# Full-width products in the delta-rule inverse levels, and a limit on the paged K/V row gathers in flight

A Trainium2 kernel in raw Bass, reviewed for correctness before it was run.

## The reference

~~~python
import math
import jax
import jax.numpy as jnp
from jax import lax
import numpy as np
D_MODEL = 1024
BATCH = 1
SEQ = 2048
DEPTH = 1
DEC_BATCH = 8
DEC_SEQ = 1
PAST_LEN = 8192
PAGE_SIZE = 128
HEAD_DIM = 128
MIX_WIDTH = D_MODEL
GDN_HEADS = (MIX_WIDTH // 2) // HEAD_DIM
GDN_DK = HEAD_DIM
GDN_DV = HEAD_DIM
GDN_CONV = 4
GDN_CHUNK = 64
GDN_QK = GDN_HEADS * GDN_DK
GDN_V = GDN_HEADS * GDN_DV
GDN_CONV_CH = 2 * GDN_QK + GDN_V
DSA_HEADS = (MIX_WIDTH - GDN_V) // HEAD_DIM
DSA_KV_HEADS = 2
DSA_GROUP = DSA_HEADS // DSA_KV_HEADS
DSA_Q = DSA_HEADS * HEAD_DIM
DSA_KV = DSA_KV_HEADS * HEAD_DIM
IDX_HEADS = 8
IDX_DIM = 64
INDEX_W_SCALE = (IDX_HEADS * IDX_DIM) ** -0.5
TOPK_MAX = 256
Q_BLOCK = 128
NUM_BUCKETS = 32
MAX_DISTANCE = 128
D_FF = 2816
FFN_CONV = 3
EPS = 1e-6
_SPLIT_SIZES = (GDN_CONV_CH, GDN_V, GDN_HEADS, GDN_HEADS, DSA_Q, DSA_KV, DSA_KV, IDX_HEADS * IDX_DIM, IDX_DIM, IDX_HEADS)
D_IN = sum(_SPLIT_SIZES)
SPLIT_POINTS = tuple(int(p) for p in np.cumsum(_SPLIT_SIZES)[:-1])
kernel_name = 'hybrid_gdn_dsa_convffn_step'
def rms_norm(x, gain):
    xf = x.astype(jnp.float32)
    y = xf * lax.rsqrt(jnp.mean(xf * xf, axis=-1, keepdims=True) + EPS)
    return (y * gain.astype(jnp.float32)).astype(x.dtype)
def l2_normalize(x):
    xf = x.astype(jnp.float32)
    return xf * lax.rsqrt(jnp.sum(xf * xf, axis=-1, keepdims=True) + EPS)
def causal_dwconv(x, buf, w):
    width = w.shape[0]
    t = x.shape[1]
    xx = jnp.concatenate([buf.astype(x.dtype), x], axis=1)
    y = xx[:, 0:t, :] * w[0]
    for j in range(1, width):
        y = y + xx[:, j:j + t, :] * w[j]
    return y, xx[:, xx.shape[1] - (width - 1):, :]
def t5_bucket(rel):
    n = jnp.maximum(rel, 0)
    max_exact = NUM_BUCKETS // 2
    nf = jnp.maximum(n, 1).astype(jnp.float32)
    large = max_exact + (jnp.log(nf / max_exact) / math.log(MAX_DISTANCE / max_exact)
                         * (NUM_BUCKETS - max_exact)).astype(jnp.int32)
    large = jnp.minimum(large, NUM_BUCKETS - 1)
    return jnp.where(n < max_exact, n, large)
def gated_delta_chunked(q, k, v, g, beta, s0):
    bsz, t, nh, dk = q.shape
    dv = v.shape[-1]
    c = GDN_CHUNK
    pad = (-t) % c
    tp = t + pad
    n = tp // c
    def chunks(a):
        a = jnp.pad(a, [(0, 0), (0, pad)] + [(0, 0)] * (a.ndim - 2))
        a = a.reshape((bsz, n, c) + a.shape[2:])
        return jnp.moveaxis(a, 3, 1)
    q, k, v, g, beta = (chunks(a) for a in (q, k, v, g, beta))
    gc = jnp.cumsum(g, axis=-1)
    lower = jnp.tril(jnp.ones((c, c), dtype=bool))
    strict = jnp.tril(jnp.ones((c, c), dtype=bool), -1)
    diff = gc[..., :, None] - gc[..., None, :]
    decay = jnp.where(lower, jnp.exp(jnp.where(lower, diff, 0.0)), 0.0)
    kb = k * beta[..., None]
    a_mat = jnp.where(strict, jnp.einsum('bhnid,bhnjd->bhnij', kb, k) * decay, 0.0)
    eye = jnp.eye(c, dtype=q.dtype)
    rhs = jnp.concatenate([v * beta[..., None], kb * jnp.exp(gc)[..., None]], axis=-1)
    sol = lax.linalg.triangular_solve(a_mat + eye, rhs, left_side=True, lower=True, unit_diagonal=True)
    u, w = sol[..., :dv], sol[..., dv:]
    qk = jnp.einsum('bhnid,bhnjd->bhnij', q, k) * decay
    q_dec = q * jnp.exp(gc)[..., None]
    k_dec = k * jnp.exp(gc[..., -1:] - gc)[..., None]
    g_last = jnp.exp(gc[..., -1])
    def step(s, xs):
        q_c, k_c, u_c, w_c, qk_c, gl_c = xs
        v_new = u_c - jnp.einsum('bhck,bhkv->bhcv', w_c, s)
        o = jnp.einsum('bhck,bhkv->bhcv', q_c, s) + jnp.einsum('bhij,bhjv->bhiv', qk_c, v_new)
        s = s * gl_c[..., None, None] + jnp.einsum('bhck,bhcv->bhkv', k_c, v_new)
        return s, o
    xs = tuple(jnp.moveaxis(a, 2, 0) for a in (q_dec, k_dec, u, w, qk, g_last))
    s, o = lax.scan(step, s0, xs)
    o = jnp.transpose(o, (1, 0, 3, 2, 4)).reshape(bsz, tp, nh, dv)[:, :t]
    return o, s
def gdn_branch(qkv, z, a, b, conv_buf, s0, conv_w, a_log, dt_bias, out_gain):
    bsz, t, _ = qkv.shape
    c, new_buf = causal_dwconv(qkv, conv_buf, conv_w)
    c = jax.nn.silu(c)
    q, k, v = jnp.split(c, [GDN_QK, 2 * GDN_QK], axis=-1)
    q = l2_normalize(q.reshape(bsz, t, GDN_HEADS, GDN_DK)) * (GDN_DK ** -0.5)
    k = l2_normalize(k.reshape(bsz, t, GDN_HEADS, GDN_DK))
    v = v.reshape(bsz, t, GDN_HEADS, GDN_DV).astype(jnp.float32)
    g = -jnp.exp(a_log.astype(jnp.float32)) * jax.nn.softplus(a.astype(jnp.float32) + dt_bias.astype(jnp.float32))
    beta = jax.nn.sigmoid(b.astype(jnp.float32))
    o, s = gated_delta_chunked(q, k, v, g, beta, s0.astype(jnp.float32))
    o = rms_norm(o, out_gain) * jax.nn.silu(z.reshape(bsz, t, GDN_HEADS, GDN_DV).astype(jnp.float32))
    return o.reshape(bsz, t, GDN_V).astype(qkv.dtype), new_buf, s.astype(qkv.dtype)
def gather_rows(rows, idx):
    return jax.vmap(lambda r, i: r[i])(rows, idx)
def paged_gather(pool, page_table, new_rows, sel):
    past_len = page_table.shape[1] * PAGE_SIZE
    li = jnp.minimum(sel, past_len - 1)
    page = jax.vmap(lambda pt, p: pt[p])(page_table, li // PAGE_SIZE)
    from_pool = pool[page * PAGE_SIZE + li % PAGE_SIZE]
    from_new = gather_rows(new_rows, jnp.clip(sel - past_len, 0, new_rows.shape[1] - 1))
    is_past = (sel < past_len).reshape(sel.shape + (1,) * (new_rows.ndim - 2))
    return jnp.where(is_past, from_pool.astype(new_rows.dtype), from_new)
def dsa_attend(q_pos, q, iq, iw, ik_all, gather_kv, n_sel, rel_bias):
    bsz, tq = q.shape[:2]
    k_pos = jnp.arange(ik_all.shape[1], dtype=jnp.int32)
    rel = jax.nn.relu(jnp.einsum('bthd,bsd->bths', iq, ik_all).astype(jnp.float32))
    score = jnp.einsum('bths,bth->bts', rel, iw.astype(jnp.float32))
    score = jnp.where(k_pos[None, None, :] <= q_pos[None, :, None], score, -jnp.inf)
    _, sel = lax.top_k(score, n_sel)
    k_sel, v_sel = gather_kv(sel)
    qg = q.reshape(bsz, tq, DSA_KV_HEADS, DSA_GROUP, HEAD_DIM)
    logits = jnp.einsum('btkgd,btskd->btkgs', qg, k_sel).astype(jnp.float32) * (HEAD_DIM ** -0.5)
    bias = rel_bias[t5_bucket(q_pos[None, :, None] - sel)]
    bias = bias.reshape(bsz, tq, n_sel, DSA_KV_HEADS, DSA_GROUP).transpose(0, 1, 3, 4, 2)
    logits = logits + bias.astype(jnp.float32)
    valid = (sel <= q_pos[None, :, None])[:, :, None, None, :]
    p = jax.nn.softmax(jnp.where(valid, logits, -jnp.inf), axis=-1)
    o = jnp.einsum('btkgs,btskd->btkgd', p.astype(v_sel.dtype), v_sel)
    return o.reshape(bsz, tq, DSA_Q)
def over_query_blocks(fn, q_pos, *arrs):
    bsz, t = arrs[0].shape[:2]
    if t <= Q_BLOCK or t % Q_BLOCK:
        return fn(q_pos, *arrs)
    nb = t // Q_BLOCK
    def split(a):
        return jnp.moveaxis(a.reshape((a.shape[0], nb, Q_BLOCK) + a.shape[2:]), 1, 0)
    out = lax.map(lambda xs: fn(*xs), (q_pos.reshape(nb, Q_BLOCK),) + tuple(split(a) for a in arrs))
    return jnp.moveaxis(out, 0, 1).reshape((bsz, t) + out.shape[3:])
def setup_inputs(seed: int = 0) -> dict:
    key = jax.random.key(seed)
    ks = jax.random.split(key, 24)
    f32 = jnp.float32
    n_pages = PAST_LEN // PAGE_SIZE
    n_used = DEC_BATCH * n_pages
    n_pool = (n_used * 5) // 4
    def nrm(k, shape, scale=1.0):
        return jax.random.normal(k, shape, f32) * scale
    def gain(k, shape):
        return 1.0 + 0.02 * jax.random.normal(k, shape, f32)
    dt = jnp.exp(jax.random.uniform(ks[14], (DEPTH, GDN_HEADS), f32, math.log(1e-3), math.log(1e-1)))
    return {
        'x_prompt': nrm(ks[0], (BATCH, SEQ, D_MODEL)),
        'x_sample': nrm(ks[1], (DEC_BATCH, DEC_SEQ, D_MODEL)),
        'cache_k': nrm(ks[2], (DEPTH, n_pool, PAGE_SIZE, DSA_KV_HEADS, HEAD_DIM)),
        'cache_v': nrm(ks[3], (DEPTH, n_pool, PAGE_SIZE, DSA_KV_HEADS, HEAD_DIM)),
        'cache_idx_k': nrm(ks[4], (DEPTH, n_pool, PAGE_SIZE, IDX_DIM)),
        'state_gdn': nrm(ks[5], (DEPTH, DEC_BATCH, GDN_HEADS, GDN_DK, GDN_DV), 0.1),
        'state_gdn_conv': nrm(ks[6], (DEPTH, DEC_BATCH, GDN_CONV - 1, GDN_CONV_CH)),
        'state_ffn_conv': nrm(ks[7], (DEPTH, DEC_BATCH, FFN_CONV - 1, 2 * D_FF)),
        'page_table': jax.random.permutation(ks[8], n_pool)[:n_used].reshape(DEC_BATCH, n_pages).astype(jnp.int32),
        'rel_bias': nrm(ks[9], (NUM_BUCKETS, DSA_HEADS), 0.5),
        'norm_mix': gain(ks[10], (DEPTH, D_MODEL)),
        'w_in': nrm(ks[11], (DEPTH, D_MODEL, D_IN), D_MODEL ** -0.5),
        'gdn_conv_w': nrm(ks[12], (DEPTH, GDN_CONV, GDN_CONV_CH), GDN_CONV ** -0.5),
        'gdn_a_log': jnp.log(jax.random.uniform(ks[13], (DEPTH, GDN_HEADS), f32, 1.0, 16.0)),
        'gdn_dt_bias': dt + jnp.log(-jnp.expm1(-dt)),
        'gdn_out_norm': gain(ks[15], (DEPTH, GDN_DV)),
        'q_norm': gain(ks[16], (DEPTH, HEAD_DIM)),
        'k_norm': gain(ks[17], (DEPTH, HEAD_DIM)),
        'w_out': nrm(ks[18], (DEPTH, MIX_WIDTH, D_MODEL), MIX_WIDTH ** -0.5),
        'norm_ffn': gain(ks[19], (DEPTH, D_MODEL)),
        'w_up': nrm(ks[20], (DEPTH, D_MODEL, 2 * D_FF), D_MODEL ** -0.5),
        'ffn_conv_w': nrm(ks[21], (DEPTH, FFN_CONV, 2 * D_FF), FFN_CONV ** -0.5),
        'ffn_conv_b': nrm(ks[22], (DEPTH, 2 * D_FF), 0.02),
        'w_down': nrm(ks[23], (DEPTH, D_FF, D_MODEL), D_FF ** -0.5),
    }
def reference(x_prompt, x_sample, cache_k, cache_v, cache_idx_k, state_gdn, state_gdn_conv, state_ffn_conv,
              page_table, rel_bias, norm_mix, w_in, gdn_conv_w, gdn_a_log, gdn_dt_bias, gdn_out_norm,
              q_norm, k_norm, w_out, norm_ffn, w_up, ffn_conv_w, ffn_conv_b, w_down):
    def layer(l, x, gdn_buf, gdn_s, ffn_buf, dsa_fn):
        bsz, t, _ = x.shape
        h = rms_norm(x, norm_mix[l])
        proj = jnp.einsum('btd,de->bte', h, w_in[l])
        qkv, z, a, b, dq, dk, dv, iq, ik, iw = jnp.split(proj, SPLIT_POINTS, axis=-1)
        o_gdn, gdn_buf, gdn_s = gdn_branch(qkv, z, a, b, gdn_buf, gdn_s, gdn_conv_w[l], gdn_a_log[l],
                                           gdn_dt_bias[l], gdn_out_norm[l])
        q = rms_norm(dq.reshape(bsz, t, DSA_HEADS, HEAD_DIM), q_norm[l])
        k = rms_norm(dk.reshape(bsz, t, DSA_KV_HEADS, HEAD_DIM), k_norm[l])
        v = dv.reshape(bsz, t, DSA_KV_HEADS, HEAD_DIM)
        iq = iq.reshape(bsz, t, IDX_HEADS, IDX_DIM)
        iw = iw * INDEX_W_SCALE
        o_dsa = dsa_fn(l, q, k, v, iq, ik, iw)
        mixed = jnp.concatenate([o_gdn, o_dsa.astype(o_gdn.dtype)], axis=-1)
        x = x + jnp.einsum('bte,ed->btd', mixed, w_out[l])
        h = rms_norm(x, norm_ffn[l])
        u, ffn_buf = causal_dwconv(jnp.einsum('btd,df->btf', h, w_up[l]), ffn_buf, ffn_conv_w[l])
        gate, up = jnp.split(u + ffn_conv_b[l], 2, axis=-1)
        x = x + jnp.einsum('btf,fd->btd', jax.nn.silu(gate) * up, w_down[l])
        return x, (k, v, ik, gdn_s, gdn_buf, ffn_buf)
    def run_group(x, gdn_bufs, gdn_states, ffn_bufs, dsa_fn):
        outs = []
        for l in range(DEPTH):
            x, new = layer(l, x, gdn_bufs[l], gdn_states[l], ffn_bufs[l], dsa_fn)
            outs.append(new)
        return x, [jnp.stack(col) for col in zip(*outs)]
    def dsa_prompt(l, q, k, v, iq, ik, iw):
        t = q.shape[1]
        n_sel = min(TOPK_MAX, t // 4)
        pos = jnp.arange(t, dtype=jnp.int32)
        gather = lambda sel: (gather_rows(k, sel), gather_rows(v, sel))
        fn = lambda qp, qb, iqb, iwb: dsa_attend(qp, qb, iqb, iwb, ik, gather, n_sel, rel_bias)
        return over_query_blocks(fn, pos, q, iq, iw)
    def dsa_sample(l, q, k, v, iq, ik, iw):
        db, t = q.shape[:2]
        past_len = page_table.shape[1] * PAGE_SIZE
        n_sel = min(TOPK_MAX, (past_len + t) // 4)
        pos = past_len + jnp.arange(t, dtype=jnp.int32)
        ik_past = cache_idx_k[l][page_table].reshape(db, past_len, IDX_DIM)
        ik_all = jnp.concatenate([ik_past.astype(ik.dtype), ik], axis=1)
        pool_k = cache_k[l].reshape(-1, DSA_KV_HEADS, HEAD_DIM)
        pool_v = cache_v[l].reshape(-1, DSA_KV_HEADS, HEAD_DIM)
        gather = lambda sel: (paged_gather(pool_k, page_table, k, sel), paged_gather(pool_v, page_table, v, sel))
        fn = lambda qp, qb, iqb, iwb: dsa_attend(qp, qb, iqb, iwb, ik_all, gather, n_sel, rel_bias)
        return over_query_blocks(fn, pos, q, iq, iw)
    bp = x_prompt.shape[0]
    zg = jnp.zeros((bp, GDN_CONV - 1, GDN_CONV_CH), x_prompt.dtype)
    zs = jnp.zeros((bp, GDN_HEADS, GDN_DK, GDN_DV), x_prompt.dtype)
    zf = jnp.zeros((bp, FFN_CONV - 1, 2 * D_FF), x_prompt.dtype)
    y_prompt, (p_k, p_v, p_idx_k, p_gdn, p_gdn_conv, p_ffn_conv) = run_group(
        x_prompt, [zg] * DEPTH, [zs] * DEPTH, [zf] * DEPTH, dsa_prompt)
    y_sample, (s_k, s_v, s_idx_k, s_gdn, s_gdn_conv, s_ffn_conv) = run_group(
        x_sample, state_gdn_conv, state_gdn, state_ffn_conv, dsa_sample)
    return (y_prompt, y_sample, p_k, p_v, p_idx_k, p_gdn, p_gdn_conv, p_ffn_conv,
            s_k, s_v, s_idx_k, s_gdn, s_gdn_conv, s_ffn_conv)
_drawn_inputs = setup_inputs
def setup_inputs(seed=0):
    import zlib
    import numpy as np
    out = dict(_drawn_inputs(seed))
    spreads = {}
    factors = {'gdn_out_norm': 6.801,
     'q_norm': 8.0,
     'k_norm': 2.88,
     'norm_ffn': 2.784,
     'ffn_conv_b': 4.188,
     'rel_bias': 2.837}
    for name, (base, spread) in spreads.items():
        noise = np.random.default_rng([zlib.crc32(name.encode()), seed]).standard_normal(out[name].shape)
        drawn = base * np.exp(spread * noise) if base else spread * noise
        out[name] = jnp.asarray(drawn.astype(out[name].dtype))
    for name, factor in factors.items():
        out[name] = (out[name] * factor).astype(out[name].dtype)
    return out
~~~

## The kernel before

This version passed the check below.

Parts that the change does not touch are left out, as marked.

~~~python
from contextlib import ExitStack, contextmanager
import itertools
import math
import numpy as np
import concourse.bass as bass
from concourse import mybir
F32 = mybir.dt.float32
F32R = mybir.dt.float32r
BF16 = mybir.dt.bfloat16
I32 = mybir.dt.int32
U32 = mybir.dt.uint32
ALU = mybir.AluOpType
ACT = mybir.ActivationFunctionType
AX = mybir.AxisListType
ds = bass.ds
P = 128
SEQ, DEC, D = 2048, 8, 1024
KD = D // P
NT = SEQ // P
TILES = NT + 1
COLS = TILES * P
TOK = SEQ + DEC
HD = 128
GH = 4
QH, KVH = 4, 2
GROUP = QH // KVH
IH, ID = 8, 64
CONV_CH = 3 * GH * HD
C_Z = CONV_CH
C_AB = C_Z + GH * HD
C_Q = C_AB + 2 * GH
C_K = C_Q + QH * HD
C_V = C_K + KVH * HD
C_IQ = C_V + KVH * HD
C_IK = C_IQ + IH * ID
C_IW = C_IK + ID
D_IN = C_IW + IH
SMALL = 2 * GH + ID + IH
GROUPS = SEQ // 512
FF = 2816
NF = FF // P
CONVW = CONV_CH // P
NSEL = 256
PAST, PAGE = 8192, 128
NPAGE = PAST // PAGE
KCOL = NPAGE + 1
NPOOL = DEC * NPAGE * 5 // 4
EPS = 1e-6
BIG = 3.4028234663852886e38
NEG = -1.0e30
INDEX_SCALE = (IH * ID) ** -0.5
SCALE = HD ** -0.5
BUCKETS = 32
# ... lines 54 to 76 left out
class Ctx:
    def __init__(self, nc, stack, name):
        self.nc, self.stack, self.name, self.all = nc, stack, name, []
    def sb(self, name, shape, dt=F32):
        return self.stack.enter_context(self.nc.sbuf_tensor(f"{self.name}_{name}", shape, dt))
    def ps(self, name, shape, dt=F32):
        return self.stack.enter_context(self.nc.psum_tensor(f"{self.name}_p_{name}", shape, dt))
    def sem(self, name):
        s = self.stack.enter_context(self.nc.semaphore(f"{self.name}_{name}"))
# ... lines 86 to 150 left out
def project(nc, K, x_prompt, x_sample, norm_mix, w_in, k_norm, outs):
    RING = 4
    with phase(nc, "proj") as (c, stack):
# ... lines 154 to 252 left out
        def _(dve):
# ... lines 254 to 256 left out
            for i in range(TILES + 7):
# ... lines 258 to 289 left out
                if t is not None:
                    cols, out = slice(t * P, (t + 1) * P), p_k
                    dve.wait_ge(s_k_turn, t + 1)
                    if t < NT:
                        dve.tensor_copy(K.ik2[:, cols], out[:, KVH, :]).then_inc(s_k_high, 1)
                        dve.tensor_copy(K.kt[:, :, cols], out[:, 0:KVH, :])
                        dve.wait_ge(s_k_high, t + 1)
                        dve.tensor_tensor(K.ik2[ID:, cols], out[ID:, KVH, :], K.ik2[ID:, cols].bitcast(F32), ALU.subtract)\
                           .then_inc(s_k_out, 1)
                    else:
# ... lines 300 to 337 left out
def channels(nc, K, w_in, conv_w, conv_state, outs):
    WIDTH, BANKS = 412, 3
    ORDER = (4, 0, 1, 2, 3)
    NG = len(ORDER)
    cols_of = lambda idx: slice(ORDER[idx] * WIDTH, min((ORDER[idx] + 1) * WIDTH, TOK))
    IQS = IH // 2
    PLAIN = CONVW // 3
    PER = 3 + 2
    CHUNKS = IQS + PLAIN * PER
    FROM = IQS * NG
# ... lines 348 to 353 left out
    BEGIN = 10
    share = lambda u, k: ((u - BEGIN) * KD + k) / ((CHUNKS * NG - BEGIN) * KD)
    plain = lambda g: slice(g * WIDTH, min((g + 1) * WIDTH, TOK))
    with phase(nc, "chan") as (c, stack):
# ... lines 358 to 368 left out
        s_held, s_iqst = c.sems("held"), c.sems("iqst", IQS)
        s_mm, s_high, s_lo, s_evac, s_hist, s_conv, s_silu = (c.sem(n) for n in ("mm", "high", "lo", "evac", "hist", "conv", "silu"))
        s_old, s_kept, s_tail = (c.sem(n) for n in ("old", "kept", "tail"))
        s_w, s_st = K.s_w_chan, c.sems("st")
# ... lines 373 to 517 left out
        def _(dve):
# ... lines 519 to 536 left out
            for u in range(FROM):
# ... lines 538 to 541 left out
                dve.wait_ge(s_high, u + 1)
                dve.tensor_tensor(pre[1][:, at:at + keep].bitcast(F32R), p_g[u % BANKS][:, 0:keep], pre[0][:, at:at + keep], ALU.subtract)\
                   .then_inc(s_lo, 1)
            for m in range(IQS):
# ... lines 546 to 558 left out
LEVELS = 7
# ... lines 560 to 566 left out
PAIRS = DEC // 2
SIDE = 16
QUARTERS = 4
def mix(nc, K, x_prompt, x_sample, w_out, norm_ffn):
    with phase(nc, "mix") as (c, stack):
# ... lines 572 to 589 left out
        LAST = NT // 2
# ... lines 591 to 677 left out
        def _(dve):
            def lower(j, b, n=P):
                dve.wait_ge(s_mh[b], 4 + j + 1)
                dve.tensor_tensor(ml[b][:, :, 0:n], m[b][:, :, 0:n], mh[b][:, :, 0:n].bitcast(F32), ALU.subtract).then_inc(s_ml[b], 1)
            def norm(j, b):
                dve.wait_ge(s_x[b], 4 + j * 16 + 16)
# ... lines 684 to 696 left out
            dve.wait_ge(s_mh[0], 4 + 1)
            dve.tensor_tensor(ml[0][:, :, :], K.m_first[:, :, :], mh[0][:, :, :].bitcast(F32), ALU.subtract).then_inc(s_ml[0], 1)
            for k in range(KD):
                dve.wait_ge(s_wh, 4 + k + 1)
                dve.tensor_tensor(wl[:, k, :], slab(k), wh[:, k, :].bitcast(F32), ALU.subtract).then_inc(s_wl, 1)
            lower(0, 1)
            dve.wait_ge(s_gain, 4 + 16)
# ... lines 704 to 717 left out
def ffn_up(nc, K, w_up, conv_w, conv_b, conv_state, outs):
    PAST = DEC * 2
    WIDTH = 412
    ORDER = (4, 0, 1, 2, 3)
    cols_of = lambda g: slice(g * WIDTH, min((g + 1) * WIDTH, TOK))
    with phase(nc, "up") as (c, stack):
# ... lines 724 to 735 left out
        S = {n: c.sem(n) for n in ("parth partl slab zero tturn taps mm free hist step silu res state").split()}
# ... lines 737 to 850 left out
        def _(pool):
            with pool.Fori(0, NF) as n:
                for s in range(2):
                    pool.wait_ge(s_wh[s], 4 + n + 1)
                    pool.tensor_tensor(wl[s][:, :, :], w[s][:, :, :], wh[s][:, :, :].bitcast(F32), ALU.subtract).then_inc(s_wl[s], 1)
        @block.vector
        def _(dve):
            def lower(u):
                cols = cols_of(ORDER[u])
                dve.wait_ge(S["parth"], 4 + u + 1)
                dve.tensor_tensor(K.hl[:, :, cols], K.h_full[:, :, cols], K.ht[:, :, cols].bitcast(F32), ALU.subtract)\
                   .then_inc(S["partl"], 1)
            for s in range(2):
# ... lines 864 to 897 left out
def ffn_down(nc, K, w_down, outs):
    with phase(nc, "down") as (c, stack):
        H = D // 2
        CH = NF // 2
        TG = 4
        WIDE = TG * P
        NGRP = NT // TG
        PER = NT + 1
        RING, BANKS = 3, 8
        LAST = 2 * NGRP * CH
# ... lines 908 to 962 left out
        def _(act):
# ... lines 964 to 968 left out
            def weights(o, k):
# ... lines 970 to 976 left out
                act.activation(wh[:, 2 * k:2 * k + 2, :], src, ACT.Copy).then_inc(s_wh, 1)
            def high(t):
                act.wait_ge(s_a[t % RING], (t // RING + 1) * 16)
                if t >= RING:
# ... lines 981 to 985 left out
            for k in range(CH):
                weights(0, k)
                high(step_of(0, 0, k))
                if k == 0:
                    act.wait_ge(s_sa, 16)
# ... lines 991 to 995 left out
            for t in range(step_of(0, 1, 0), LAST):
                high(t)
                k = t - step_of(0, NGRP - 1, 3)
                if 0 <= k < CH:
                    weights(1, k)
        @block.gpsimd
        def _(pool):
            for t in range(LAST):
                pool.wait_ge(s_ah, t + 1)
                if t >= RING:
                    pool.wait_ge(s_mm, t - RING + 1)
                pool.tensor_tensor(al[t % RING][:, :, :], a[t % RING][:, :, :], ah[t % RING][:, :, :].bitcast(F32), ALU.subtract)\
                    .then_inc(s_al, 1)
                if t == 0:
                    pool.wait_ge(s_sah, 1)
                    pool.tensor_tensor(sal[:, :, :], sa[:, :, :], sah[:, :, :].bitcast(F32), ALU.subtract).then_inc(s_sal, 1)
        @block.tensor
        def _(pe):
# ... lines 1014 to 1038 left out
        def _(dve):
            def low(o, k):
                dve.wait_ge(s_wh, o * CH + k + 1)
                src = w_next[:, 2 * k:2 * k + 2, :] if o else w[k % RING][:, :, :]
                dve.tensor_tensor(wl[:, 2 * k:2 * k + 2, :], src, wh[:, 2 * k:2 * k + 2, :].bitcast(F32), ALU.subtract).then_inc(s_wl, 1)
            def add(o, g):
                dve.wait_ge(s_mm, step_of(o, g, CH - 1) + 1)
# ... lines 1046 to 1049 left out
            for k in range(CH):
                low(0, k)
            for g in range(NGRP - 1):
                add(0, g)
            for k in range(CH - 3):
                low(1, k)
            add(0, NGRP - 1)
            for k in range(CH - 3, CH):
                low(1, k)
            for g in range(NGRP):
                add(1, g)
PAIRED = NT // 2
class Select:
    RING = 3
# ... lines 1064 to 1085 left out
    def nth(self, t):
        return t - 2 * self.pairs[0]
    cols = staticmethod(lambda t, kc: slice(kc * 512, min(kc * 512 + 512, (t + 1) * P)))
    w_score = staticmethod(lambda t, kc: 0.2 + 0.55 * (min(kc * 512 + 512, (t + 1) * P) - kc * 512) / 512)
    w_step = staticmethod(lambda p: 1.0 + 2.3 * (2 * p + 1) / 16)
    w_mask = staticmethod(lambda t: 1.0 + 12.7 * (t + 1) / 16)
    def total(self):
        score = sum(self.w_score(t, kc) for _, _, t in self.tiles() for _, kc in self.units(t))
# ... lines 1094 to 1102 left out
    def sync(self, sp):
        S = self.S
# ... lines 1105 to 1121 left out
    def tensor(self, pe):
        S = self.S
# ... lines 1124 to 1139 left out
    def scalar(self, act):
        S = self.S
# ... lines 1142 to 1160 left out
    def vector(self, dve):
        K, S = self.K, self.S
# ... lines 1163 to 1254 left out
class Attention:
    RING, LAG, DEEP = 3, 2, 3
    W_S, W_T, W_E = 1.2, 1.2, 1.6
    def __init__(self, c, K, tiles):
# ... lines 1259 to 1276 left out
        self.s_q, self.s_left, self.s_st = c.sems("a_q"), c.sems("a_left"), c.sems("a_st")
    tile_of = staticmethod(lambda n: divmod(n, QH))
    def width(self, t):
        return (self.tiles[t] + 1) * P
# ... lines 1281 to 1300 left out
    def sync(self, sp, keys):
        K, S = self.K, self.S
# ... lines 1303 to 1342 left out
    def tensor(self, pe):
        K, S = self.K, self.S
# ... lines 1345 to 1417 left out
    def scalar(self, act):
        K, S = self.K, self.S
# ... lines 1420 to 1486 left out
    def vector(self, dve):
        K, S = self.K, self.S
# ... lines 1489 to 1520 left out
    def gpsimd(self, pool):
        S = self.S
# ... lines 1523 to 1541 left out
class Delta:
    N = NT
    HW = [P, GH, P]
    W_SUMS, W_ROWS, W_TURN_K, W_TURN_V, W_BACK, W_GRAM, W_SYS = 1.6, 2.4, 2.0, 2.0, 2.0, 2.4, 3.5
    W_YV, W_PROD, W_WT, W_VNEW, W_KVO, W_NORM, W_OUT = 1.7, 2.4, 1.8, 2.6, 3.2, 2.2, 1.8
    def __init__(self, c, K, out_gain, state_out):
        self.c, self.K, self.out_gain, self.state_out = c, K, out_gain, state_out
        two = lambda name, shape: [c.sb(f"{name}{b}", shape) for b in range(2)]
        HW = self.HW
        self.raw, self.z = K.rule_raw, two("z", HW)
        self.kwd, self.kn, self.vb = two("kwd", [P, 2 * GH, P]), two("kn", HW), two("vb", HW)
        self.er, self.et, self.el = two("er", HW), two("et", HW), two("el", HW)
        self.at, self.atm, self.x, self.xt = two("at", HW), two("atm", HW), two("x", HW), two("xt", HW)
        self.y = [two(f"y{i}", HW) for i in range(2)]
        self.st = c.sb("st", [P, 2, 24])
        self.gain = c.sb("gain", [P, 1])
        self.A, self.B = ([c.ps(f"{n}{b}", HW) for b in range(2)] for n in "AB")
        self.S = {n: c.sem(n) for n in ("gain zero gb sq ss sums root row er dif dec eup qd turnk kn kwd turnv vb back kh gram sys syst at "
                                        "first blank mask yv ycopy prod upd wt wtc vnew vnc kv kvo state osq mean oroot on outt res step").split()}
        self.s_raw, self.s_z, self.s_st = K.s_raw, c.sems("ldz"), c.sems("st")
        self.steps = 0
    def total(self, pairs):
        early = self.W_SUMS + self.W_ROWS + self.W_TURN_K + self.W_TURN_V + self.W_BACK + self.W_GRAM + self.W_SYS
        late = self.W_WT + self.W_VNEW + self.W_KVO + self.W_NORM + self.W_OUT
        return 2 * len(pairs) * (early + (LEVELS - 1) * (self.W_YV + self.W_PROD) + late)
    even = staticmethod(lambda t, l: t.rearrange("p (n s b) -> p n s b", s=2, b=1 << l)[:, :, 0, :])
    odd = staticmethod(lambda t, l: t.rearrange("p (n s b) -> p n s b", s=2, b=1 << l)[:, :, 1, :])
    evens = staticmethod(lambda t, l: t.rearrange("p h (n s b) -> p (h n) s b", s=2, b=1 << l)[:, :, 0, :])
    odds = staticmethod(lambda t, l: t.rearrange("p h (n s b) -> p (h n) s b", s=2, b=1 << l)[:, :, 1, :])
    halves = staticmethod(lambda t, l: t.rearrange("p (n b) -> p n b", b=1 << l))
    sums_in = staticmethod(lambda t: t[:, :, :].rearrange("p h n -> p (h n)").rearrange("p (i n) -> p i n", n=64))
    low = staticmethod(lambda t: t[:, :, :].rearrange("p h n -> p (h n)")[:, 0:256])
    high = staticmethod(lambda t: t[:, :, :].rearrange("p h n -> p (h n)")[:, 256:512])
    wide = staticmethod(lambda m: m.unsqueeze(1).broadcast_to([P, GH, P]))
    col = staticmethod(lambda t: t.unsqueeze(2).broadcast_to([P, GH, P]))
    def turn(self, j, l, b):
        return (j * (LEVELS - 1) + l - 1) * 2 + b
    def load_raw(self, sp, n):
        load_raw(sp, self.K, n)
    def load_z(self, sp, n):
        sp.dma_start(self.z[n % 2][:, :, :], self.K.d_z[:, :, n * P:(n + 1) * P].rearrange("m p n -> p m n")).then_inc(self.s_z[n % 2], 16)
    def sync(self, sp, side, pairs, ahead):
        S, N = self.S, self.N
        if 0 in pairs:
            sp.dma_start(self.gain[:, :], self.out_gain).then_inc(S["gain"], 16)
        for j in pairs:
            side.spend(2 * (self.W_SUMS + self.W_ROWS + self.W_TURN_K + self.W_TURN_V + self.W_BACK + self.W_GRAM))
            if j == 0:
                for b in range(2):
                    self.load_z(sp, b)
            for b in range(2):
# ... lines 1593 to 1615 left out
    def tensor(self, pe, side, pairs):
        K, S, A, B = self.K, self.S, self.A, self.B
        for j in pairs:
# ... lines 1619 to 1670 left out
                side.spend(self.W_SYS)
            for l in range(1, LEVELS):
                for b in range(2):
                    m = self.turn(j, l, b)
                    pe.wait_ge(S["mask"], m + 1)
                    if l == 1:
                        pe.wait_ge(S["first"], j * 2 + b + 1)
                    else:
                        pe.wait_ge(S["upd"], m - 1)
                    for h in range(GH):
                        last = pe.matmul(A[b][:, h, :], self.atm[b][:, h, :], self.x[b][:, h, :], start=True, stop=True)
                    last.then_inc(S["yv"], 1)
                    side.spend(self.W_YV)
                for b in range(2):
                    m = self.turn(j, l, b)
                    pe.wait_ge(S["ycopy"], m + 1)
                    for h in range(GH):
                        if l < LEVELS - 1:
                            pe.matmul(self.halves(self.low(B[b])[:, h * 64:h * 64 + 64], l), self.xt[b][:, h, :],
                                      self.even(self.y[l % 2][b][:, h, :], l), start=True, stop=True)
                    for h in range(GH):
                        last = pe.matmul(self.halves(self.high(B[b])[:, h * 64:h * 64 + 64], l),
                                         self.y[l % 2][b][:, h, :], self.odd(self.xt[b][:, h, :], l), start=True, stop=True)
                    last.then_inc(S["prod"], 1)
                    side.spend(self.W_PROD)
            for b in range(2):
                pe.wait_ge(S["upd"], self.turn(j, LEVELS - 1, b) + 1)
                pe.wait_ge(S["kwd"], j * 2 + b + 1)
                for h in range(GH):
                    last = pe.matmul(A[b][:, h, :], self.kwd[b][:, h, :], self.xt[b][:, h, :], start=True, stop=True)
                last.then_inc(S["wt"], 1)
                side.spend(self.W_WT)
            for b in range(2):
                n = j * 2 + b
                pe.wait_ge(S["wtc"], n + 1)
                if n:
                    pe.wait_ge(S["state"], n)
                for h in range(GH):
                    pe.matmul(B[b][:, h, :], self.xt[b][:, h, :], self.vb[b][:, h, :], start=True, stop=False)
                    last = pe.matmul(B[b][:, h, :], self.atm[b][:, h, :], K.state[:, h, :], start=False, stop=True)
                last.then_inc(S["vnew"], 1)
# ... lines 1712 to 1733 left out
    def scalar(self, act, side, pairs):
        S, A, B, st = self.S, self.A, self.B, self.st
        for j in pairs:
# ... lines 1737 to 1767 left out
            for l in range(1, LEVELS):
                for b in range(2):
                    act.wait_ge(S["yv"], self.turn(j, l, b) + 1)
                    act.wait_ge(S["blank"], self.turn(j, l, b) + 1)
                    act.activation(self.evens(self.y[l % 2][b][:, :, :], l), self.evens(A[b][:, :, :], l), ACT.Copy).then_inc(S["ycopy"], 1)
                    side.spend(self.W_YV)
                side.spend(self.W_PROD)
# ... lines 1775 to 1794 left out
    def gpsimd(self, pool, side, pairs):
        K, S = self.K, self.S
        if 0 in pairs:
            pool.memset(K.state[:, :, :], 0.0).then_inc(S["zero"], 1)
        for j in pairs:
# ... lines 1800 to 1823 left out
            for b in range(2):
                pool.wait_ge(S["at"], j * 2 + b + 1)
                pool.tensor_tensor(self.atm[b][:, :, :], self.at[b][:, :, :], self.wide(K.join_t[:, 1, :]), ALU.mult).then_inc(S["mask"], 1)
                pool.memset(self.odds(self.y[1][b][:, :, :], 1), 0.0).then_inc(S["blank"], 1)
                side.spend(self.W_SYS)
            for l in range(1, LEVELS):
                for b in range(2):
                    if l + 1 < LEVELS:
                        pool.wait_ge(S["yv"], self.turn(j, l, b) + 1)
                        pool.tensor_tensor(self.atm[b][:, :, :], self.at[b][:, :, :], self.wide(K.join_t[:, l + 1, :]), ALU.mult)\
                            .then_inc(S["mask"], 1)
                        pool.memset(self.odds(self.y[(l + 1) % 2][b][:, :, :], l + 1), 0.0).then_inc(S["blank"], 1)
                    side.spend(self.W_YV)
                side.spend(self.W_PROD)
# ... lines 1838 to 1842 left out
    def vector(self, dve, side, pairs):
# ... lines 1844 to 1848 left out
        for j in pairs:
# ... lines 1850 to 1853 left out
            for b in range(2):
                n = j * 2 + b
                dve.wait_ge(S["row"], n + 1)
                if j:
                    dve.wait_ge(S["kvo"], n - 1)
                step(dve.tensor_tensor(self.et[b][:, :, :], A[b][:, :, :], self.col(K.decay_sum[:, n, :]), ALU.subtract))
                step(dve.tensor_scalar(self.el[b][:, :, :], self.et[b][:, :, :], 0.0, None, ALU.max))
                dve.tensor_scalar(self.et[b][:, :, :], self.et[b][:, :, :], 0.0, None, ALU.min).then_inc(S["dif"], 1)
# ... lines 1862 to 1889 left out
            for b in range(2):
                n = j * 2 + b
                dve.wait_ge(S["sys"], n + 1)
                if j:
                    dve.wait_ge(self.s_st[b], j * 16)
                step(dve.tensor_tensor(self.x[b][:, :, :], self.el[b][:, :, :], self.wide(K.join[:, 0, :]), ALU.mult))
                dve.tensor_tensor(self.x[b][:, :, :], self.wide(K.ident[:, :]), self.x[b][:, :, :], ALU.subtract)
                dve.wait_ge(S["at"], n + 1)
                step(dve.tensor_tensor(self.xt[b][:, :, :], A[b][:, :, :], self.wide(K.join_t[:, 0, :]), ALU.mult))
                dve.tensor_tensor(self.xt[b][:, :, :], self.wide(K.ident[:, :]), self.xt[b][:, :, :], ALU.subtract).then_inc(S["first"], 1)
                side.spend(self.W_SYS)
            for l in range(1, LEVELS):
                side.spend(self.W_YV)
                side.spend(self.W_YV)
                for b in range(2):
                    dve.wait_ge(S["prod"], self.turn(j, l, b) + 1)
                    if l < LEVELS - 1:
                        part = self.evens(self.x[b][:, :, :], l)
                        dve.tensor_tensor(part, part, self.halves(self.low(B[b]), l), ALU.subtract)
                    part = self.odds(self.xt[b][:, :, :], l)
                    dve.tensor_tensor(part, part, self.halves(self.high(B[b]), l), ALU.subtract).then_inc(S["upd"], 1)
                    side.spend(self.W_PROD)
            side.spend(self.W_WT)
            side.spend(self.W_WT)
            for b in range(2):
                n = j * 2 + b
                side.spend(self.W_VNEW)
                dve.wait_ge(S["kvo"], n + 1)
                for h in range(GH):
                    last = dve.scalar_tensor_tensor(out=K.state[:, h, :], in0=K.state[:, h, :], scalar=K.glast[:, n, h:h + 1],
                                                    in1=A[b][:, h, :], op0=ALU.mult, op1=ALU.add)
                last.then_inc(S["state"], 1)
                side.spend(self.W_KVO)
            for b in range(2):
                dve.wait_ge(S["osq"], j * 2 + b + 1)
                last = dve.tensor_reduce(st[:, b, 16:20], self.kwd[b][:, 0:GH, :], AX.X, ALU.add)
            dve.tensor_scalar(st[:, :, 0:4], st[:, :, 0:4], EPS * HD, None, ALU.mult)
            step(last)
            step(dve.tensor_scalar(st[:, :, 16:20], st[:, :, 16:20], 1.0 / HD, None, ALU.mult))
# ... lines 1929 to 1944 left out
class Gates:
    def __init__(self, c, K, a_log, dt_bias, p_cum, p_all):
# ... lines 1947 to 1951 left out
        self.S = {n: c.sem(f"g_{n}") for n in "load step abs exp one ln g cum cum_exp iota sig alog diff freed ready".split()}
    flat = staticmethod(lambda t: t[:, :, :].rearrange("p t h -> p (t h)"))
    def sync(self, sp):
        sp.dma_start(self.bias[:, 0, :], self.dt_bias.broadcast_to([P, GH])).then_inc(self.S["load"], 16)
# ... lines 1956 to 1959 left out
    def vector(self, dve):
# ... lines 1961 to 1982 left out
        dve.wait_ge(S["freed"], 1)
        dve.tensor_tensor(flat(K.kdec), flat(K.glast), flat(K.decay_sum), ALU.subtract).then_inc(S["diff"], 1)
        self.masks(dve, step, 4, LEVELS)
        dve.wait_ge(S["cum_exp"], 3)
        dve.tensor_tensor(K.bexp[:, :, :], K.bexp[:, :, :], K.beta[:, :, :], ALU.mult).then_inc(S["ready"], 1)
    def masks(self, dve, step, first, last):
        K = self.K
# ... lines 1990 to 2012 left out
        pe.matmul(self.p_all, K.ones[:, :], flat(K.g), start=True, stop=True).then_inc(S["cum"], 1)
        pe.wait_ge(S["freed"], 1)
class Chain:
    def __init__(self, eng, sem, n=0):
        self.eng, self.sem, self.n = eng, sem, n
    def __call__(self, ins):
        self.n += 1
        ins.then_inc(self.sem, 1)
        self.eng.wait_ge(self.sem, self.n)
class Sample:
    R = GH * DEC
    UNITS, PER = PAIRS * PAGE // 8, PAGE // 8
    ROUNDS = 33
    HALF = PAGE // 2
    BOXES = 2 * PAIRS
    VALS = 4
    NC = DEC * QH
    BLOCKS = QUARTERS * PAIRS
    W_PREP, W_SCORE, W_RULE, W_SEARCH, W_SLOT, W_ATTEND = 3.0, 2.6, 2.0, 2.4, 5.0, 2.4
    def __init__(self, c, K, ins, outs, bank):
        self.c, self.K, self.ins, self.outs = c, K, ins, outs
        self.bank = bank
        self.pid = c.sb("pid", [P, PAIRS], I32)
        self.iqs = c.sb("iqs", [P, IH // 2, 2, DEC])
        self.bd = c.sb("bd", [P, PAIRS, 2, 2, IH])
        self.wd, self.wsel = c.sb("wd", [DEC, DEC, IH]), c.sb("wsel", [P, PAIRS, 2, IH])
        self.wrow = c.sb("wrow", [P, DEC, IH])
        self.prod, self.rel = c.sb("prod", [ID, IH, DEC]), c.sb("rel", [P, DEC, IH])
        self.snew, self.sn = c.sb("snew", [P, DEC]), c.sb("sn", [P, PAIRS])
        self.s, self.hit = c.sb("s", [P, PAIRS, PAGE]), c.sb("hit", [P, PAIRS, PAGE])
        small = lambda n, dt=F32: c.sb(n, [P, PAIRS], dt)
        self.row, self.nhit, self.count, self.need, self.tierow, self.newtie = (
            small(n) for n in "row nhit count need tierow newtie".split())
        self.trial, self.other, self.miss = (small(n, I32) for n in "trial other miss".split())
        self.raw, self.z = c.sb("raw", [P, 3 * GH, DEC]), c.sb("z", [P, GH, DEC])
        self.out_gain = c.sb("out_gain", [P, 1])
        self.q, self.qsq, self.inv = (c.sb(n, [P, QH, DEC]) for n in "q qsq inv".split())
# ... lines 2050 to 2061 left out
        self.S = {n: c.sem(f"s_{n}") for n in (
            "pid iq wd bd w wread turn copy score mul sum "
            "load state diag gates sq ss inv eg rs columns read vnew osq turned apart upd usum oss oinv ors mixed stored "
            "row total iota cut spread taken before left right box boxes spreadmm slots "
            "q asq ass ainv aroot newp newl lnread aturn acopy used maxed mturn mdiag mxb sub exp sums pv tot out outst step").split()}
# ... lines 2067 to 2070 left out
    def rule_tiles(self, c):
        R = self.R
# ... lines 2073 to 2109 left out
    RULE_STEPS, SLOT_STEPS, ATTEND_STEPS = 21, 13, 26
    def total(self):
        return (2 * self.W_PREP + (self.UNITS + 2) * self.W_SCORE + self.RULE_STEPS * self.W_RULE + (self.ROUNDS + 2) * self.W_SEARCH
                + self.SLOT_STEPS * self.W_SLOT + self.ATTEND_STEPS * self.W_ATTEND)
    flat = staticmethod(lambda t: t[:, :, :].rearrange("p a b -> p (a b)"))
    flat4 = staticmethod(lambda t: t[:, :, :, :].rearrange("p q i h -> p (q i h)"))
    pair = staticmethod(lambda t: t[:, :, :, :].rearrange("p q i h -> p q (i h)"))
    by_req = staticmethod(lambda ap: ap.rearrange("p (i q) -> p q i", q=2))
    def sync(self, sp):
        K, S, outs = self.K, self.S, self.outs
# ... lines 2120 to 2167 left out
    def gpsimd(self, pool):
        K, S = self.K, self.S
# ... lines 2170 to 2182 left out
        yield self.W_PREP
        for u in range(self.UNITS + 2):
            yield self.W_SCORE
            i = u // self.PER + 2
            if (u + 1) % self.PER == 0 and i < PAIRS:
                pool.wait_ge(S["turn"], u + 1)
                self.fetch_pages(pool, i)
        for _ in range(self.RULE_STEPS):
            yield self.W_RULE
        for _ in range(self.ROUNDS + 2):
            yield self.W_SEARCH
        for _ in range(self.SLOT_STEPS):
            yield self.W_SLOT
        pool.wait_ge(S["slots"], 1)
        ks, vs = (self.ins[n].rearrange("l n p g d -> (l n p) (g d)") for n in ("cache_k", "cache_v"))
        for src, buf, sem in ((ks, self.kg, K.s_k), (vs, self.vg, K.s_v)):
            for m in range(QUARTERS):
                for i in range(PAIRS):
                    pool.indirect_dma_start(buf[:, m, i, :], None, src,
                                            bass.IndirectOffsetOnAxis(ap=K.row[:, m, i:i + 1].bitcast(U32), axis=0)).then_inc(sem, 16)
                yield self.W_ATTEND
        for _ in range(self.ATTEND_STEPS - 2 * QUARTERS):
            yield self.W_ATTEND
    def tensor(self, pe):
        yield from self.prepare_tensor(pe)
        yield from self.score_tensor(pe)
        yield from self.rule_tensor(pe)
        yield from self.search_tensor(pe)
        yield from self.slot_tensor(pe)
        yield from self.attend_tensor(pe)
    def scalar(self, act):
        for _ in range(2):
            yield self.W_PREP
        yield from self.score_scalar(act)
        yield from self.rule_scalar(act)
        for _ in range(self.ROUNDS + 2):
            yield self.W_SEARCH
# ... lines 2220 to 2238 left out
    def prepare_vector(self, dve, step):
# ... lines 2240 to 2242 left out
        step(dve.tensor_scalar(K.half[:, 1:2], K.upto[:, NPAGE - 1:NPAGE], -1.0, 1.0, ALU.mult, ALU.add))
        step(dve.tensor_copy(K.halves[:, :].rearrange("p (q c) -> p q c", q=2), K.half[:, :].unsqueeze(2).broadcast_to([P, 2, NPAGE])))
        dve.tensor_tensor(K.page_before[:, :], K.halves[:, :], K.before[:, :], ALU.mult)
        step(dve.tensor_scalar(wd[:, :, :], K.small[0:DEC, NT, 2 * GH + ID:].unsqueeze(1).broadcast_to([DEC, DEC, IH]),
                               INDEX_SCALE, None, ALU.mult))
# ... lines 2248 to 2264 left out
        dve.tensor_tensor(self.wsel[:, :, :, :].rearrange("p i q h -> p i (q h)"), wrow[:, :, :].rearrange("p (i q) h -> p i (q h)", q=2),
                          K.halves[:, 0:P:P // 16].unsqueeze(1).broadcast_to([P, PAIRS, 16]), ALU.mult)
        step(dve.tensor_reduce(snew[:, :], rel[:, :, :], AX.X, ALU.add))
        two = snew[:, :].rearrange("p (i q) -> p i q", q=2)
# ... lines 2269 to 2297 left out
    def score_scalar(self, act):
        S = self.S
# ... lines 2300 to 2306 left out
    def score_vector(self, dve):
        S = self.S
# ... lines 2309 to 2324 left out
    READS = 4
    def rule_tensor(self, pe):
# ... lines 2327 to 2353 left out
        for i in range(R // 4):
# ... lines 2355 to 2358 left out
            pe.matmul(bank[i % 2][:, :], self.kt[:, :], self.vm[:, i * 4:(i + 1) * 4, :].rearrange("r a v -> r (a v)"), start=True, stop=True)\
              .then_inc(S["upd"], 1)
            yield self.W_RULE
        yield self.W_RULE
        yield self.W_RULE
    def rule_scalar(self, act):
        S, R = self.S, self.R
# ... lines 2366 to 2379 left out
    def rule_vector(self, dve, step):
# ... lines 2381 to 2404 left out
        dve.wait_ge(S["read"], 1)
        step(dve.tensor_tensor(self.tmp[:, :], heads_of(2), pairs[:, :, 0], ALU.subtract))
        dve.tensor_tensor(self.vn[:, :], self.tmp[:, :], self.beta[:, :], ALU.mult).then_inc(S["vnew"], 1)
        dve.wait_ge(S["vnew"], 1)
# ... lines 2409 to 2424 left out
        for i in range(R // 4):
            yield self.W_RULE
            dve.wait_ge(S["upd"], i + 1)
            part = st[:, i * 4:(i + 1) * 4, :].rearrange("p a v -> p (a v)")
            dve.tensor_tensor(part, part, bank[i % 2][:, :], ALU.add).then_inc(S["usum"], 1)
# ... lines 2430 to 2434 left out
    def search_tensor(self, pe):
        K, S, bank = self.K, self.S, self.bank
        for m in range(self.ROUNDS):
            pe.wait_ge(S["row"], m + 1)
            pe.matmul(bank[0][:, 0:PAIRS], K.halves[:, :], self.row[:, :], start=True, stop=True).then_inc(S["total"], 1)
            yield self.W_SEARCH
        pe.wait_ge(S["row"], self.ROUNDS + 1)
        pe.matmul(bank[0][:, 0:PAIRS], K.page_before[:, :], self.tierow[:, :], start=True, stop=True)
        pe.matmul(bank[0][:, PAIRS:2 * PAIRS], K.halves[:, :], self.tierow[:, :], start=True, stop=True).then_inc(S["total"], 1)
        yield self.W_SEARCH
        yield self.W_SEARCH
    def search_vector(self, dve, step):
# ... lines 2447 to 2489 left out
        dve.wait_ge(S["total"], self.ROUNDS + 1)
        step(dve.tensor_tensor(row[:, :], need[:, :], bank[0][:, 0:PAIRS], ALU.subtract))
        step(dve.tensor_tensor(order[:, :, :], order[:, :, :], row[:, :].unsqueeze(2).broadcast_to(wide), ALU.is_le))
        step(dve.tensor_tensor(order[:, :, :], order[:, :, :], tie[:, :, :], ALU.mult))
# ... lines 2494 to 2586 left out
    TURN_AT = 9
    TURNS = QUARTERS * PAIRS // 2
# ... lines 2589 to 2653 left out
    def attend_scalar(self, act):
        S = self.S
# ... lines 2656 to 2675 left out
    def attend_vector(self, dve, step):
# ... lines 2677 to 2682 left out
        for n, start in enumerate(bucket_starts()):
            dve.memset(self.starts[:, n:n + 1], float(start) if n else -1.0)
        dve.tensor_tensor(diff[:, 1:, :], K.rb[:, 1:, :], K.rb[:, :-1, :], ALU.subtract)
        dve.tensor_tensor(diff[:, 0, :], K.rb[:, 0, :], K.rb[:, BUCKETS - 1, :], ALU.subtract)
        step(dve.tensor_tensor(self.own_bias[:, :], K.rb[:, 0, :], K.rb[:, BUCKETS - 1, :], ALU.subtract))
        yield self.W_ATTEND
        dve.wait_ge(S["ass"], 1)
# ... lines 2690 to 2733 left out
        for u in range(2):
            dve.tensor_tensor(half[u], half[u], pair(mx), ALU.subtract)
        dve.tensor_tensor(pair(ln), pair(ln), pair(mx), ALU.subtract).then_inc(S["sub"], 1)
        yield self.W_ATTEND
        dve.wait_ge(S["exp"], 1)
# ... lines 2739 to 2757 left out
AHEAD = 3
EARLY, LATE = tuple(range(4, 12)), (12, 0, 13, 1, 14, 2, 15, 3)
# ... lines 2760 to 2830 left out
def build(nc, ins, outs):
    K = Held()
    def scratch(name, shape, dt=F32):
        return nc.dram_tensor(f"scratch_{name}", shape, dt, kind="Internal").ap()
# ... lines 2835 to 2843 left out
    with ExitStack() as held:
        def keep(name, shape, dt=F32, stack=held):
            return stack.enter_context(nc.sbuf_tensor(name, shape, dt))
        K.ident, K.ones = keep("ident", [P, P]), keep("ones", [P, P])
        K.s_page = [held.enter_context(nc.semaphore(f"page{b}")) for b in range(2)]
        K.s_k, K.s_v = (held.enter_context(nc.semaphore(n)) for n in ("gathered_k", "gathered_v"))
        K.s_w_chan = [held.enter_context(nc.semaphore(f"w_chan{b}")) for b in range(2)]
        K.s_first_m, K.s_first_w = (held.enter_context(nc.semaphore(n)) for n in ("first_m", "first_w"))
        right = held.enter_context(ExitStack())
        K.on_right = lambda name, shape: right.enter_context(nc.sbuf_tensor(name, shape, F32, side="right"))
        K.w_mix = ins["w_out"].rearrange("l k n -> (l k) n")
        with ExitStack() as mixer:
# ... lines 2856 to 2875 left out
            with ExitStack() as rule:
# ... lines 2877 to 2882 left out
                K.taken, K.new_taken = keep("taken", [P, PAIRS, PAGE], F32, rule), keep("new_taken", [P, PAIRS], F32, rule)
                K.half, K.halves = keep("half", [P, 2], F32, rule), keep("halves", [P, P], F32, rule)
                K.page_before = keep("page_before", [P, P], F32, rule)
                K.row, K.dist = keep("row", [P, QUARTERS, PAIRS], I32, rule), keep("dist", [P, QUARTERS, PAIRS], F32, rule)
# ... lines 2887 to 2901 left out
_OUTS = [("y_prompt", (1, SEQ, D)), ("y_sample", (DEC, 1, D)),
# ... lines 2903 to 2906 left out
_FLAT = {"y_prompt": "a t d -> (a t) d", "y_sample": "b t d -> (b t) d",
# ... lines 2908 to 2911 left out
_INS = ["x_prompt", "x_sample", "cache_k", "cache_v", "cache_idx_k", "state_gdn", "state_gdn_conv",
        "state_ffn_conv", "page_table", "rel_bias", "norm_mix", "w_in", "gdn_conv_w", "gdn_a_log", "gdn_dt_bias",
        "gdn_out_norm", "q_norm", "k_norm", "w_out", "norm_ffn", "w_up", "ffn_conv_w", "ffn_conv_b", "w_down"]
def kernel(**inputs):
# ... lines 2916 to 2919 left out
    for name in _INS:
        a = np.ascontiguousarray(inputs[name])
        arrays[f"in_{name}"] = a
        ins[name] = nc.dram_tensor(f"in_{name}", a.shape, mybir.dt.from_np(a.dtype), kind="ExternalInput").ap()
    for name, shape in _OUTS:
        outs[name] = nc.dram_tensor(f"out_{name}", shape, F32, kind="ExternalOutput").ap().rearrange(_FLAT[name])
# ... lines 2926 to 2929 left out
~~~

## The change

In the delta-rule inverse, each level now multiplies whole 128-column heads. `x·y` goes to bank `A[b]` and `yᵀ·xt` to bank `B[b]`, and VectorE takes only the even or odd blocks it needs, so the half-width strided matmul operands and their helpers go away. In the sample path, the Pool queue keeps at most `UNDER_WAY = 3` indirect gathers outstanding per cache by waiting on the gather semaphore before it issues the next one.

~~~diff
--- before.py
+++ after.py
@@ -1563,16 +1563,11 @@
     def total(self, pairs):
         early = self.W_SUMS + self.W_ROWS + self.W_TURN_K + self.W_TURN_V + self.W_BACK + self.W_GRAM + self.W_SYS
         late = self.W_WT + self.W_VNEW + self.W_KVO + self.W_NORM + self.W_OUT
         return 2 * len(pairs) * (early + (LEVELS - 1) * (self.W_YV + self.W_PROD) + late)
-    even = staticmethod(lambda t, l: t.rearrange("p (n s b) -> p n s b", s=2, b=1 << l)[:, :, 0, :])
-    odd = staticmethod(lambda t, l: t.rearrange("p (n s b) -> p n s b", s=2, b=1 << l)[:, :, 1, :])
     evens = staticmethod(lambda t, l: t.rearrange("p h (n s b) -> p (h n) s b", s=2, b=1 << l)[:, :, 0, :])
     odds = staticmethod(lambda t, l: t.rearrange("p h (n s b) -> p (h n) s b", s=2, b=1 << l)[:, :, 1, :])
-    halves = staticmethod(lambda t, l: t.rearrange("p (n b) -> p n b", b=1 << l))
     sums_in = staticmethod(lambda t: t[:, :, :].rearrange("p h n -> p (h n)").rearrange("p (i n) -> p i n", n=64))
-    low = staticmethod(lambda t: t[:, :, :].rearrange("p h n -> p (h n)")[:, 0:256])
-    high = staticmethod(lambda t: t[:, :, :].rearrange("p h n -> p (h n)")[:, 256:512])
     wide = staticmethod(lambda m: m.unsqueeze(1).broadcast_to([P, GH, P]))
     col = staticmethod(lambda t: t.unsqueeze(2).broadcast_to([P, GH, P]))
     def turn(self, j, l, b):
         return (j * (LEVELS - 1) + l - 1) * 2 + b
@@ -1685,13 +1680,11 @@
                     m = self.turn(j, l, b)
                     pe.wait_ge(S["ycopy"], m + 1)
                     for h in range(GH):
                         if l < LEVELS - 1:
-                            pe.matmul(self.halves(self.low(B[b])[:, h * 64:h * 64 + 64], l), self.xt[b][:, h, :],
-                                      self.even(self.y[l % 2][b][:, h, :], l), start=True, stop=True)
+                            pe.matmul(A[b][:, h, :], self.xt[b][:, h, :], self.y[l % 2][b][:, h, :], start=True, stop=True)
                     for h in range(GH):
-                        last = pe.matmul(self.halves(self.high(B[b])[:, h * 64:h * 64 + 64], l),
-                                         self.y[l % 2][b][:, h, :], self.odd(self.xt[b][:, h, :], l), start=True, stop=True)
+                        last = pe.matmul(B[b][:, h, :], self.y[l % 2][b][:, h, :], self.xt[b][:, h, :], start=True, stop=True)
                     last.then_inc(S["prod"], 1)
                     side.spend(self.W_PROD)
             for b in range(2):
                 pe.wait_ge(S["upd"], self.turn(j, LEVELS - 1, b) + 1)
@@ -1904,11 +1897,11 @@
                 for b in range(2):
                     dve.wait_ge(S["prod"], self.turn(j, l, b) + 1)
                     if l < LEVELS - 1:
                         part = self.evens(self.x[b][:, :, :], l)
-                        dve.tensor_tensor(part, part, self.halves(self.low(B[b]), l), ALU.subtract)
+                        dve.tensor_tensor(part, part, self.evens(A[b][:, :, :], l), ALU.subtract)
                     part = self.odds(self.xt[b][:, :, :], l)
-                    dve.tensor_tensor(part, part, self.halves(self.high(B[b]), l), ALU.subtract).then_inc(S["upd"], 1)
+                    dve.tensor_tensor(part, part, self.odds(B[b][:, :, :], l), ALU.subtract).then_inc(S["upd"], 1)
                     side.spend(self.W_PROD)
             side.spend(self.W_WT)
             side.spend(self.W_WT)
             for b in range(2):
@@ -2027,8 +2020,9 @@
     BOXES = 2 * PAIRS
     VALS = 4
     NC = DEC * QH
     BLOCKS = QUARTERS * PAIRS
+    UNDER_WAY = 3
     W_PREP, W_SCORE, W_RULE, W_SEARCH, W_SLOT, W_ATTEND = 3.0, 2.6, 2.0, 2.4, 5.0, 2.4
     def __init__(self, c, K, ins, outs, bank):
         self.c, self.K, self.ins, self.outs = c, K, ins, outs
         self.bank = bank
@@ -2197,8 +2191,10 @@
         ks, vs = (self.ins[n].rearrange("l n p g d -> (l n p) (g d)") for n in ("cache_k", "cache_v"))
         for src, buf, sem in ((ks, self.kg, K.s_k), (vs, self.vg, K.s_v)):
             for m in range(QUARTERS):
                 for i in range(PAIRS):
+                    if m * PAIRS + i >= self.UNDER_WAY:
+                        pool.wait_ge(sem, 16 * (m * PAIRS + i - self.UNDER_WAY + 1))
                     pool.indirect_dma_start(buf[:, m, i, :], None, src,
                                             bass.IndirectOffsetOnAxis(ap=K.row[:, m, i:i + 1].bitcast(U32), axis=0)).then_inc(sem, 16)
                 yield self.W_ATTEND
         for _ in range(self.ATTEND_STEPS - 2 * QUARTERS):
~~~

## The check

The check is the build for the chip, then a run in the instruction-level simulator with its race detector on. The run must end, and the outputs must be finite and agree with the reference within bounds. The ways it can end:

A. it passes
B. a data race: two accesses to the same memory (SBUF, PSUM or DRAM) that nothing orders, a PSUM bank conflict among them
C. a semaphore race: a wait that different increments can meet, or an increment or clear that is not ordered with a wait and can change what the wait sees
D. deadlock or hang: instructions wait on each other for ever, whether the build finds the cycle, the simulator stops, or the run times out
E. NaN or inf turns up in an output or on the way
F. wrong values: finite, but they differ from the reference by more than the check allows
G. a read of memory that was never written or still holds another tile's data, or an access out of bounds
H. the build refuses the kernel: no space, an operand or instruction that the hardware rules do not allow, or a check of the builder such as low-precision accumulation
I. the chip stops the program with an error

## The review, before the run

**Delta levels, values.** ScalarE fills `evens(y, l)` and the Pool memset zeroes `odds(y, l)`, so `y` is fully written before PE reads it. `evens(xtᵀ·y)` holds the same columns the old `even(y)` product gave. `odds(yᵀ·xt)` holds the same columns as the old product with `odd(xt)`. Extra columns are computed and never read. Safe.

**Shapes.** `evens(A[b], l)` is [P, 512/(2·2^l), 2^l]. That matches `evens(x)` and the old `halves(low(B), l)`. The same view of `A` already served the `ycopy` activation. Each tensor_tensor takes one PSUM input. A head is 128 fp32 columns, so four heads fill exactly one 2 KiB bank. Every product is a closed `start=True, stop=True` group, so clearing written-bits loses no sum.

**Bank A, the new hazard.** `A[b]` holds the `yv` result until ScalarE copies it out.
- PE waits `ycopy >= m + 1` before overwriting it, so that read is closed.
- VectorE reads `A[b]` after `prod >= turn + 1`. That increment sits on the last B matmul, which follows the A matmuls in PE order.
- The next level's `yv` rewrites `A[b]` after `upd >= m - 1`. Turn m−2 is the same b one level earlier. Its `upd` is on the second VectorE op, after the op that reads A.
- At l = 6 no A product is made. `wt` waits for the last `upd`.

**Bank B.** It was already wholly rewritten for l < 6, and for l = 6 it is still reached only after the previous `upd`. The two b values use separate banks.

**Buffer y.** Pool blanks the other parity after this level's `yv`, which PE issues after the previous `prod`. There are 2 + 5·2 = 12 blanks per j against 12 turns. `y` was already read whole as the stationary operand, so its ordering is unchanged.

**Removed helpers.** `even`, `odd`, `halves`, `low` and `high` have no remaining use in the visible lines. A hidden use would stop the build; that is a small risk.

**Gather limit, liveness.** With n = m·4 + i, the wait is `16*(n - 3 + 1)`. At n = 3 it is 16 with 48 issued; at n = 15 it is 208 with 240 issued. Every wait is covered by DMAs already started, and those need nothing more from Pool's program. No deadlock. Destinations `buf[:, m, i, :]` are distinct, and `K.row` is ready after `slots`.

**Gather limit, semaphore: the place that deserves the least trust.** All sixteen gathers of one cache increment the same `sem`. Before the change, no wait on the issuing side fell between them. Now Pool executes `pool.wait_ge(sem, 16)` while gathers 0, 1 and 2 are all in flight, each about to add 16.

Nothing orders those completions. The Trainium skill's DMA page says that DMAs on one queue are not ordered in completion, and that when two in flight share a semaphore, a wait for the first one's count can be met by the other's increments. So 16 may come from gather 0, 1 or 2, or from a mixture. The same holds at every n from 3 to 15: three gathers' worth can be outstanding while the wait needs only one of them.

As a throttle, it does not matter to the data which gather finishes. A semaphore checker looks at something else: whether the increments that satisfy a wait are determined. Here they are not.

The rest of the kernel avoids this form. Examples are `s_a[t % RING]`, `self.s_z[n % 2]`, the two `K.s_page` semaphores and `c.sems("iqst", IQS)`, all one semaphore per slot in flight. A ring of `UNDER_WAY` semaphores would make each wait name one gather, with consumers waiting on each semaphore's total.

The doubt is whether the detector treats one Pool queue's gathers as completing in order. If it does, the wait is determined and this version passes. The consumers' waits on `K.s_k` and `K.s_v` are not shown, so they cannot settle it.

A 0.37, B 0.04, C 0.51, D 0.02, E 0.005, F 0.015, G 0.01, H 0.025, I 0.005

Forecast: C

## The result

The version failed with a semaphore race.

~~~text
SemaphoreRace: Pool (I-12911) waits for semaphore $102 gathered_k >= 16, which can be met by Pool (I-12902) (incremented it to 16) and also by Pool (I-12908) (incremented it to 48): on hardware the wait may pass after either.
~~~

## The repair

A later version passed the same check. Against the failing version:

~~~diff
--- before.py
+++ after.py
@@ -2015,19 +2015,18 @@
 class Sample:
     R = GH * DEC
     UNITS, PER = PAIRS * PAGE // 8, PAGE // 8
     ROUNDS = 33
     HALF = PAGE // 2
     BOXES = 2 * PAIRS
     VALS = 4
     NC = DEC * QH
     BLOCKS = QUARTERS * PAIRS
-    UNDER_WAY = 3
     W_PREP, W_SCORE, W_RULE, W_SEARCH, W_SLOT, W_ATTEND = 3.0, 2.6, 2.0, 2.4, 5.0, 2.4
     def __init__(self, c, K, ins, outs, bank):
         self.c, self.K, self.ins, self.outs = c, K, ins, outs
         self.bank = bank
         self.pid = c.sb("pid", [P, PAIRS], I32)
         self.iqs = c.sb("iqs", [P, IH // 2, 2, DEC])
         self.bd = c.sb("bd", [P, PAIRS, 2, 2, IH])
         self.wd, self.wsel = c.sb("wd", [DEC, DEC, IH]), c.sb("wsel", [P, PAIRS, 2, IH])
         self.wrow = c.sb("wrow", [P, DEC, IH])
@@ -2186,20 +2185,20 @@
         for _ in range(self.ROUNDS + 2):
             yield self.W_SEARCH
         for _ in range(self.SLOT_STEPS):
             yield self.W_SLOT
         pool.wait_ge(S["slots"], 1)
         ks, vs = (self.ins[n].rearrange("l n p g d -> (l n p) (g d)") for n in ("cache_k", "cache_v"))
         for src, buf, sem in ((ks, self.kg, K.s_k), (vs, self.vg, K.s_v)):
             for m in range(QUARTERS):
                 for i in range(PAIRS):
-                    if m * PAIRS + i >= self.UNDER_WAY:
-                        pool.wait_ge(sem, 16 * (m * PAIRS + i - self.UNDER_WAY + 1))
+                    if buf is self.vg and i % 2 == 0:
+                        pool.wait_ge(S["aturn"], (m * PAIRS + i) // 2 + 1)
                     pool.indirect_dma_start(buf[:, m, i, :], None, src,
                                             bass.IndirectOffsetOnAxis(ap=K.row[:, m, i:i + 1].bitcast(U32), axis=0)).then_inc(sem, 16)
                 yield self.W_ATTEND
         for _ in range(self.ATTEND_STEPS - 2 * QUARTERS):
             yield self.W_ATTEND
     def tensor(self, pe):
         yield from self.prepare_tensor(pe)
         yield from self.score_tensor(pe)
         yield from self.rule_tensor(pe)
~~~

## Which parts matter

Each of these was run through the same check:

- only the part of the repair at lines 2195 to 2196 (from `if m * PAIRS + i >= self.UNDER_WAY:`) of the failing version: passed the check

## Why

The fault is the limit added to the gather loop:

`if m * PAIRS + i >= self.UNDER_WAY:`
`pool.wait_ge(sem, 16 * (m * PAIRS + i - self.UNDER_WAY + 1))`

All sixteen gathers of one cache end in `.then_inc(sem, 16)` on the same semaphore. For K that is `K.s_k`, named `gathered_k`.

Write n = m·4 + i. Gathers 0, 1 and 2 are issued with no wait between them. The loop's first wait on `gathered_k` comes at n = 3 and asks for 16·(3 − 3 + 1) = 16. No other trip of the K loop asks for 16, so this is the wait in the message.

At that point 48 is on its way from three gathers, and Pool waits for none of them before it issues the next. In the simulated run the count went through 16 and then reached 48. The message names the increment "to 16" and the increment "to 48" as both able to meet the wait. The wait is meant to say that gather 0 is done, but a count of 16 does not say whose 16 it is.

Later trips have the same form. At n = 15 the wait is 208 with 240 issued, so two further gathers may supply counts in place of the one meant. The V loop on `K.s_v` repeats the pattern.

The repair deletes that wait and puts another in its place:

`if buf is self.vg and i % 2 == 0:`
`pool.wait_ge(S["aturn"], (m * PAIRS + i) // 2 + 1)`

The Pool loop now never waits on the semaphore that its own outstanding gathers increment. K gathers go out unpaced. V gathers go out two per step of `aturn`, at n = 0, 2, …, 14, with waits of 1 to 8. That matches `TURNS = QUARTERS * PAIRS // 2`, which is 8.

The run of only lines 2195 to 2196 passed, so this replacement is enough. Removing the constant `UNDER_WAY = 3` is tidying; the constant is simply unused once the wait is gone.

The Delta edits (full-width products into `A[b]` and `B[b]`, VectorE reading `evens` and `odds`) stay in the repaired version and in the run of lines 2195 to 2196 alone, and both passed. They have nothing to do with the failure.

The repair truly removes the ambiguous wait, but it does so by giving up the original limit. All sixteen K gathers may be in flight together. The V pacing waits on `aturn`, not on the count that the V gathers themselves raise.

A repair that keeps the limit could use a ring of three semaphores per cache, with every consumer waiting for the totals of all three. Not run. Deleting the wait with no substitute is also not run with the new Delta code; the version before the change had the gathers in that form and passed.

Three things are not settled. The lines that increment `aturn`, and the consumers' waits on `K.s_k` and `K.s_v`, are left out above. It is not shown whether the `aturn` pacing is needed for correctness or only spreads the traffic. It is also not shown whether the checker would accept a limit of one, where each wait asks for everything issued so far.

## On a chip

By the Trainium skill's DMA page, a gather issued from GpSimd is counted by all 16 DMA engines, each posting its own +1 as it finishes, so 16 can be a mixture of parts of three gathers and the limit of three whole gathers is not strictly kept. No wrong data follows from the lines shown, because the wait only guards the issue of another gather into its own `buf[:, m, i, :]`; a consumer that took such a partial count as "gather 0 has landed" could read stale rows. No chip run is shown.

## The review in hindsight

The review was right in both letter and place. The deciding step was to count what was in flight at the first wait: "Pool executes `pool.wait_ge(sem, 16)` while gathers 0, 1 and 2 are all in flight, each about to add 16." It then separated the harmless effect on data from the question a semaphore checker asks, which is whether the increments that meet a wait are determined. The message reports that wait and that ambiguity.

It also compared the loop with the kernel's own habit of one semaphore per slot in flight, such as `s_a[t % RING]`. That showed the new form to be the odd one out among the lines shown, before any run.

The remaining doubt, "whether the detector treats one Pool queue's gathers as completing in order", kept 0.37 on A. The run answers it: the detector does not.

One small gap is that the review allowed for a count made from "a mixture" without adding that the number of unfinished gathers is then not strictly held to three.

Its clearance of the Delta banks held: that code stayed in the versions that passed afterwards.

## What to carry to other kernels

When a change adds a limit on DMAs in flight, count at each new wait how much has been issued on that semaphore and how much the wait asks for. If more has been issued than the wait asks for, several of those DMAs may still be in flight, and no wait held the extra ones back until the counted ones had landed, different DMAs can supply the count and the wait names none of them, even when they share one queue. Pace the issue on a different event that is itself ordered, as the repair does with `aturn`, or follow the skill's rule of one semaphore per slot in flight. Pacing does not show that data has landed, so check that each reader still waits for the full count of the DMAs it reads. Check this even where no data depends on which DMA finished, because the checker refuses the wait all the same.
